# A change to a kernel

A Trainium2 kernel in raw Bass for eight cores. Each change is traced through the code before it is run; then its result is given, and at the end why.

## The inputs

From the reference program:

~~~python
D_MODEL = 1024
BATCH = 1
SEQ = 2048
DEPTH = 1
CHUNK = 64
WINDOW = 128
WIN_CHUNKS = WINDOW // CHUNK
A_HEADS = 8
A_KV_HEADS = 2
A_HEAD_DIM = 64
A_GROUP = A_HEADS // A_KV_HEADS
A_WIDTH = A_HEADS * A_HEAD_DIM
A_KV_WIDTH = A_KV_HEADS * A_HEAD_DIM
B_HEADS = 4
B_KEY_DIM = 64
B_VAL_DIM = 128
B_QK_WIDTH = B_HEADS * B_KEY_DIM
B_WIDTH = B_HEADS * B_VAL_DIM
B_GATE_RANK = 16
B_GATE_NORM = 16.0
N_BRANCHES = 2
RMS_EPS = 1e-6
NEG_INF = -1e30
SPLIT_SIZES = (A_WIDTH, A_KV_WIDTH, A_KV_WIDTH, A_WIDTH,
               B_QK_WIDTH, B_QK_WIDTH, B_WIDTH, B_WIDTH,
               B_GATE_RANK, N_BRANCHES * D_MODEL)
D_IN = (A_WIDTH + 2 * A_KV_WIDTH + A_WIDTH + 2 * B_QK_WIDTH + 2 * B_WIDTH
        + B_GATE_RANK + N_BRANCHES * D_MODEL)
kernel_name = "hybrid_swa_sink_gla_adaln"
_drawn_inputs = setup_inputs
def setup_inputs(seed: int = 0) -> dict:
    key = jax.random.key(seed)
    ks = jax.random.split(key, 14)
    f32 = jnp.float32
    x = jax.random.normal(ks[0], (BATCH, SEQ, D_MODEL), f32)
    c = jax.random.normal(ks[1], (BATCH, D_MODEL), f32)
    ada_w = jax.random.normal(ks[2], (DEPTH, D_MODEL, 3 * D_MODEL), f32) * (0.5 * D_MODEL ** -0.5)
    ada_b = jax.random.normal(ks[3], (DEPTH, 3 * D_MODEL), f32) * 0.02
    norm_g = 1.0 + 0.02 * jax.random.normal(ks[4], (DEPTH, D_MODEL), f32)
    w_in = jax.random.normal(ks[5], (DEPTH, D_MODEL, D_IN), f32) * (D_MODEL ** -0.5)
    w_alpha = jax.random.normal(ks[6], (DEPTH, B_GATE_RANK, B_QK_WIDTH), f32) * (B_GATE_RANK ** -0.5)
    b_alpha = jax.random.normal(ks[7], (DEPTH, B_QK_WIDTH), f32) * 0.1
    sinks = jax.random.normal(ks[8], (DEPTH, A_HEADS), f32) * 0.5
    head_norm_g = 1.0 + 0.02 * jax.random.normal(ks[9], (DEPTH, B_VAL_DIM), f32)
    w_branch_a = jax.random.normal(ks[10], (DEPTH, A_WIDTH, D_MODEL), f32) * (A_WIDTH ** -0.5)
    w_branch_b = jax.random.normal(ks[11], (DEPTH, B_WIDTH, D_MODEL), f32) * (B_WIDTH ** -0.5)
    w_out = jax.random.normal(ks[12], (DEPTH, D_MODEL, D_MODEL), f32) * (D_MODEL ** -0.5)
    final_norm_g = 1.0 + 0.02 * jax.random.normal(ks[13], (D_MODEL,), f32)
    return {"x": x, "c": c, "ada_w": ada_w, "ada_b": ada_b, "norm_g": norm_g,
            "w_in": w_in, "w_alpha": w_alpha, "b_alpha": b_alpha, "sinks": sinks,
            "head_norm_g": head_norm_g, "w_branch_a": w_branch_a, "w_branch_b": w_branch_b,
            "w_out": w_out, "final_norm_g": final_norm_g}
def setup_inputs(seed=0):
    import zlib
    import numpy as np
    out = dict(_drawn_inputs(seed))
    spreads = {}
    factors = {'ada_b': 5.238,
     'norm_g': 8.0,
     'b_alpha': 8.0,
     'sinks': 8.0,
     'head_norm_g': 29.23,
     'final_norm_g': 7.645}
    for name, (base, spread) in spreads.items():
        noise = np.random.default_rng([zlib.crc32(name.encode()), seed]).standard_normal(out[name].shape)
        drawn = base * np.exp(spread * noise) if base else spread * noise
        out[name] = __import__('jax').numpy.asarray(drawn.astype(out[name].dtype))
    for name, factor in factors.items():
        out[name] = (out[name] * factor).astype(out[name].dtype)
    return out
~~~

## The kernel

This version passes the check below. Parts that the changes do not touch are left out, as marked.

~~~python
import numpy as np
import concourse.bass as bass
from concourse import mybir
CORES = 8
P = 128
D = 1024
SEQ = 2048
NT = SEQ // CORES
TB = NT // P
KB = D // P
HALO = 64
NTH = HALO + NT
CHUNK = 64
A_HEADS, A_GROUP, A_DIM = 8, 4, 64
WIN = 2 * CHUNK
UNITS = TB * 2
B_HEADS, B_K, B_V = 4, 64, 128
RANK = 16
KZ = B_HEADS * B_K + RANK
# ... lines 20 to 24 left out
PAIRS = BLOCKS // 2
PREFIX = BLOCKS - TB
OWN = PAIRS - 1
XT_RING, XT_MORE, XR_RING, XR_MORE, KZ_RING = 6, 2, 8, 2, 4
# ... lines 29 to 38 left out
LOW_RANK_AT = (0, 32, 64)
SUMMED_FROM = 3
LOW_RANK_ROWS = LOW_RANK_AT[2] + RANK + 1
# ... lines 42 to 44 left out
TABLES = dict(mod_b=24, norm_g=8, head_g=1, c=KB, ident=P, valid=BLOCKS, later=P, upto=P, suffix=P, chunks=2, dist=2 * WIN)
TABLES_FIRST = 24 + 8 + 1 + KB + P + BLOCKS
PIECES = ((0, 0, 512), (1, 0, 512), (0, 512, 512), (1, 512, 256), (1, 768, 256))
ORDER = [("kz", s) for s in range(BLOCKS)]
ORDER += [("qa", b) for b in range(4)] + [("k", 0), ("v", 0), ("qb", 0), ("qb", 1)]
ORDER += [("ga", 0), ("ga", 1), ("vb", 0), ("vb", 1), ("s", 0), ("s", 1), ("gb", 0), ("gb", 1)]
ORDER += [("zm", n) for n in range(16)]
# ... lines 52 to 61 stand in the diff
def build(nc, ada_t, x_rows, x_cols, x_own, wkz_in, w_in, w_alpha, sinks, final_g,
          tables_in, out):
    F32, F32R, I32 = mybir.dt.float32, mybir.dt.float32r, mybir.dt.int32
# ... lines 65 to 86 left out
    xr = place("xr", [P, XR_RING - XR_MORE, D])
    scan_keys_at = cursor[0]
    wkz_hi = place("wkz_hi", [P, KB, KZ], F32R)
    wkz_lo = place("wkz_lo", [P, KB, KZ], F32R)
# ... lines 91 to 97 left out
    xr_more = place("xr_more", [P, XR_MORE, D], at=w_lo_at + 4 * D * ROWS_MORE_SLOT)
# ... lines 99 to 138 left out
    wkz_raw = place("wkz_raw", [P, KB, KZ], at=early_at)
# ... lines 140 to 148 left out
    cursor[0] = max(cursor[0], early_at + size_of([P, KB, KZ]))
    lscr = place("lscr", [P, 2, 256])
# ... lines 151 to 156 left out
    kz = place("kz", [P, KZ_RING, 2, KZ])
    kz_own = place("kz_own", [P, 2, KZ])
# ... lines 159 to 161 left out
    earlier = place("earlier", [LOW_RANK_AT[1] + 1, 256], F32R)
    ksum = place("ksum", [P, 256])
    kz_row = place("kz_row", [P, KZ])
    rs_row = place("rs_row", [P, NTH])
    w_al = place("w_al", [LOW_RANK_ROWS, 256], F32R)
    zaT = place("zaT", [LOW_RANK_ROWS, 2, 2 * P], F32R)
# ... lines 168 to 171 left out
    ones = place("ones", [P, P])
# ... lines 173 to 187 left out
    mod_col, norm_col, half_g, c_col, ident, chunks, valid = (table[n] for n in ("mod_b", "norm_g", "head_g", "c", "ident", "chunks", "valid"))
# ... lines 189 to 201 left out
    bank = [nc.alloc_psum_tensor(f"bank{i}", [P, 512], F32) for i in range(8)]
    g_acc, c_acc, acc, z = bank[0:4], bank[4], bank[5:7], bank[7]
# ... lines 204 to 207 left out
    names = """first_loaded consts_loaded low_rank_loaded wkz_loaded xo_loaded final_loaded res_loaded stored
        tanh_c c_two_ready c_full_row c_ready cols_squared cols_added cols_summed scale_summed shift_summed gate_summed gscale_ready shift_ready
        wkz_hi_ready wkz_ready kzrow_full kzrow_ready masks_ready gate_full gate_row_ready
        xt_hi_ready xt_ready xr_squared seed_ready rs_ready rsrow_full rsrow_ready h_scaled h_hi_ready h_ready
        acc_full raw_read kz_ready w_al_cleared w_al_hi_ready w_al_ready zaT_full zaT_hi_ready zaT_ready z_full log_ready la_ready la_hi_ready la_lo_ready
# ... lines 213 to 219 left out
    (first_loaded, consts_loaded, low_rank_loaded, wkz_loaded, xo_loaded, final_loaded, res_loaded, stored, tanh_c, c_two_ready,
     c_full_row, c_ready, cols_squared, cols_added, cols_summed, scale_summed, shift_summed, gate_summed, gscale_ready,
     shift_ready, wkz_hi_ready, wkz_ready, kzrow_full, kzrow_ready, masks_ready, gate_full, gate_row_ready, xt_hi_ready,
     xt_ready, xr_squared, seed_ready, rs_ready, rsrow_full, rsrow_ready, h_scaled, h_hi_ready, h_ready, acc_full,
     raw_read, kz_ready, w_al_cleared, w_al_hi_ready, w_al_ready, zaT_full, zaT_hi_ready, zaT_ready, z_full, log_ready,
     la_ready, la_hi_ready, la_lo_ready, c_full, c_read, earlier_ready, kd_ready, g_done, g_read, ksum_ready, ksum_full,
# ... lines 226 to 234 left out
    xr_loaded = [sem(f"xr_loaded{i}") for i in range(XR_RING)]
    own_loaded = [sem(f"own_loaded{i}") for i in range(TB)]
    w_loaded = [sem(f"w_loaded{i}") for i in range(RING)]
    CONSTS = 2
    LOW_RANK_PARTS = 3
    def own(p):
# ... lines 241 to 246 stand in the diff
        r = s % n
        return more[:, r - n + n_more, :] if r >= n - n_more else main[:, r, :]
    def rows_of(s):
        return own_rows[:, s - PREFIX, :] if s >= PREFIX else in_ring(xr, xr_more, XR_RING, XR_MORE, s)
# ... lines 251 to 253 left out
        return in_ring(xt_raw, xt_raw_more, XT_RING, XT_MORE, s)
    def cols_low_of(s):
        return in_ring(xt_lo, xt_lo_more, XT_RING, XT_MORE, s)
    def cols_high_of(s):
        return in_ring(xt_hi, xt_hi_more, XT_RING, XT_MORE, s)
    def square_room(s):
        return xr[:, XR_RING - XR_MORE - 2 + s % 2, :]
    def rows_landed(s):
        return (own_loaded[s - PREFIX], 16) if s >= PREFIX else (xr_loaded[s % XR_RING], 16 * (s // XR_RING + 1))
    def key_bank(s):
        return g_acc[s - 2] if 2 <= s < KEY_LEAD else acc[s % 2]
    def la_of(p):
        return la_hi[:, p % 2], la_lo[:, p % 2]
    def kz_of(s):
        return kz_own[:, s % 2, :] if s >= PREFIX else kz[:, (s // 2) % KZ_RING, s % 2, :]
# ... lines 269 to 302 left out
    with block:
        @block.sync
        def _(sp):
            def ada(dst, group, tiles, loaded, i):
                k, n = tiles[i][0], len(tiles[i])
                sp.dma_start(dst[:, k:k + n, :], ada_t[8 * group + k:8 * group + k + n].rearrange("j p d -> p j d")
# ... lines 309 to 319 left out
            def cols(s):
                if XT_RING - XT_MORE <= s < XT_RING:
                    sp.wait_ge(scale_summed, KB)
                elif s >= XT_RING:
                    sp.wait_ge(acc_full, s - XT_RING + 1)
                sp.dma_start(cols_raw_of(s), x_cols[s]).then_inc(xt_loaded[s % XT_RING], 16)
            def rows(s):
                if XR_RING - XR_MORE - 2 <= s < XR_RING - XR_MORE:
                    sp.wait_ge(cols_summed, BY_COLUMN)
                elif XR_RING - XR_MORE <= s < XR_RING:
                    sp.wait_ge(shift_summed, KB)
                elif XR_RING <= s < PREFIX:
                    sp.wait_ge(g_done, s - XR_RING + 1)
                sp.dma_start(rows_of(s), x_rows[s]).then_inc(rows_landed(s)[0], 16)
            def quarter(q):
                if q < RING:
                    sp.wait_ge(shift_summed, KB)
                    if ROWS_MORE_SLOT <= q < ROWS_MORE_SLOT + XR_MORE:
                        sp.wait_ge(g_done, XR_RING)
# ... lines 339 to 344 left out
            cols(0)
            scale(2)
            cols(1)
            cols(2)
            scale(3)
            cols(3)
            scale(4)
            sp.dma_start(sink8, sinks.partition_broadcast(P)).then_inc(consts_loaded, 16)
            for at, n in zip(LOW_RANK_AT, (RANK + 1, RANK, RANK + 1)):
                sp.dma_start(w_al_raw[at:at + n, :], w_alpha[0:n, :]).then_inc(low_rank_loaded, 16)
            cols(4)
            shift_part(0)
            cols(5)
            shift_part(1)
            cols(6)
            shift_part(2)
            cols(7)
            shift_part(3)
            cols(8)
# ... lines 364 to 375 stand in the diff
            cols(12)
            cols(13)
            rows(8)
            rows(9)
            cols(14)
            rows(10)
            gate(1)
            cols(15)
            rows(11)
            for q in range(4):
                quarter(q)
            rows(12)
            rows(13)
# ... lines 389 to 404 left out
        def _(pool):
            T = nc.gpsimd.tensor_tensor
            pool.wait_ge(final_loaded, 16)
            for n, (i, c0, width) in enumerate(PIECES):
                cols = slice(c0, c0 + width)
                pool.wait_ge(res_ready, n + 1)
                T(product[:, i, cols], res[:, i, cols], final_row[:, cols], ALU.mult).then_inc(multiplied, 1)
        @block.tensor
        def _(pe):
            mm = nc.tensor.matmul
            def three(o, a_hi, a_lo, b_hi, b_lo, start, stop):
                mm(o, a_hi, b_hi, start=start, stop=False)
                mm(o, a_hi, b_lo, start=False, stop=False)
                return mm(o, a_lo, b_hi, start=False, stop=stop)
# ... lines 419 to 423 left out
            def key_terms(s, k):
                cols = slice(k * P, (k + 1) * P)
                return three(key_bank(s)[:, :KZ], cols_high_of(s)[:, cols], cols_low_of(s)[:, cols], wkz_hi[:, k, :], wkz_lo[:, k, :],
# ... lines 427 to 445 left out
            def spread_c():
                pe.wait_ge(c_two_ready, 1)
                for k in range(KB):
                    last = mm(g_acc[k // 4][:, (k % 4) * P:(k % 4 + 1) * P], c_two[:, k:k + 1].to_broadcast([P, P]), ident,
                              start=True, stop=True)
# ... lines 451 to 459 stand in the diff
                    last = mm(z[:, :KZ], shift[:, k:k + 1].to_broadcast([P, P]), wkz_raw[:, k, :], start=k == 0, stop=k == KB - 1)
                    if k == KB - 1:
# ... lines 462 to 473 stand in the diff
                    pe.wait_ge(w_al_ready, 1)
# ... lines 475 to 481 stand in the diff
                pe.wait_ge(la_lo_ready, p + 1)
                if p:
                    pe.wait_ge(c_read, p)
                else:
                    pe.wait_ge(rs_ready, 1)
                parts = (hi, lo)
                if p >= SUMMED_FROM:
                    pe.wait_ge(earlier_ready, p - SUMMED_FROM + 1)
                    n = LOW_RANK_AT[1] + 1
                    mm(c_acc[:].rearrange("p (i n) -> p i n", i=2), all_r[0:n, :], earlier[:].unsqueeze(1).to_broadcast([n, 2, 256]),
                       start=True, stop=False, skip_group_check=True)
                elif p:
                    for part in la_of(p - 1):
                        mm(c_acc[:], upto_r[:], part, start=False, stop=False, skip_group_check=True)
                        mm(c_acc[:, 0:256], all_r[:], part[:, 1], start=False, stop=False, skip_group_check=True)
                for part in parts:
                    mm(c_acc[:], later_r[:], part, start=p == 0 and part is hi, stop=False, skip_group_check=True)
                    last = mm(c_acc[:, 256:512], all_r[:], part[:, 0], start=False, stop=part is lo, skip_group_check=True)
                last.then_inc(c_full, 1)
            def outer(s):
                p, i = s // 2, s % 2
                pe.wait_ge(*rows_landed(s))
                if i == 0:
# ... lines 505 to 510 stand in the diff
                last.then_inc(g_done, 1)
            def rms_rows():
                pe.wait_ge(rs_ready, 1 + RMS_ORDER.index(OWN) + 1)
                pe.wait_ge(la_ready, 3)
                mm(z[:, 0:HALO], rs[:, 0:1].to_broadcast([P, P]), ident[:, P - HALO:P], start=True, stop=True)
                for i in range(TB):
                    last = mm(z[:, HALO + i * P:HALO + (i + 1) * P], rs[:, BLOCKS - 1 - i:BLOCKS - i].to_broadcast([P, P]), ident,
                              start=True, stop=True)
                last.then_inc(rsrow_full, 1)
            def gate_rows():
                pe.wait_ge(gate_summed, KB + 1)
                pe.wait_ge(state_ready, TB)
                for k in range(KB):
                    last = mm((ps_s, ps_x)[k // 4][:, (k % 4) * P:(k % 4 + 1) * P], gate_col[:, k:k + 1].to_broadcast([P, P]), ident,
# ... lines 525 to 540 left out
            def transposed(name, panel, c0, b_hi, b_lo, n, first, last_fill, ks=ALL, parts_ready=None):
                cols = slice(c0, c0 + P)
                return fill(name, panel, ks, first, last_fill,
                            lambda o, k, wh, wl, st, sp_: three(o[:, :n], wh[:, cols], wl[:, cols], b_hi[:, k, -n:], b_lo[:, k, -n:], st, sp_),
                            parts_ready)
            def by_token(name, panel, a_hi, a_lo, t0, first, last_fill, c0=0, n=512, parts_ready=None):
                rows, cols = slice(t0, t0 + P), slice(c0, c0 + n)
                return fill(name, panel, ALL, first, last_fill,
                            lambda o, k, wh, wl, st, sp_: three(o[:, :n], a_hi[:, k, rows], a_lo[:, k, rows], wh[:, cols], wl[:, cols], st, sp_),
                            parts_ready)
            def own_chunk_sums():
                pe.wait_ge(c_read, OWN)
                pe.wait_ge(la_ready, PAIRS)
                mm(ps_t[1][:], suffix, la_own[:], start=True, stop=True)
                for hp in range(2):
                    for i in range(TB):
                        a = hp * 4 + 2 * i
                        last = mm(ps_t[0][:, a:a + 2], la_own[:, TB - 1 - i, hp * P:(hp + 1) * P], chunks, start=True, stop=True)
                last.then_inc(cum_full, 1)
            def key_sum():
                pe.wait_ge(ksum_ready, 1)
                pe.wait_ge(g_read, 4)
                mm(ps_x[:, 0:256], ones[:], ksum[:], start=True, stop=True).then_inc(ksum_full, 1)
            def evacuated(name):
                pe.wait_ge(acc_free[FILL[name] % 2], freed(name))
            def v_transpose():
                evacuated(("v", 0))
                pe.wait_ge(g_read, 4)
                for c2 in range(2):
                    for i in range(TB):
                        at = i * P + c2 * CHUNK
                        last = nc.tensor.transpose(ps_o[:, (c2 * TB + i) * P:(c2 * TB + i + 1) * P], vT[:, at:at + WIN], ident)
                last.then_inc(vT_full, 1)
            def scores(u):
# ... lines 575 to 582 left out
                rows = slice(g * A_DIM, (g + 1) * A_DIM)
                for j in range(A_GROUP):
                    for c2 in range(2):
                        at = i * P + c2 * CHUNK
                        last = mm(ps_s[c2 * CHUNK:(c2 + 1) * CHUNK, j * WIN:(j + 1) * WIN], qT[rows, j, at:at + CHUNK],
                                  kT[rows, at:at + WIN], start=True, stop=True)
                last.then_inc(scores_full, 1)
            def transpose_probs(u):
# ... lines 591 to 597 left out
                for j in range(A_GROUP):
                    last = nc.tensor.transpose(ps_p[u % 2][:, j * P:(j + 1) * P], probs[:, u % 2, j, :], ident)
                last.then_inc(ptrans_full, 1)
            def attend(u):
# ... lines 602 to 608 left out
                for j in range(A_GROUP):
                    for c2 in range(2):
                        queries = slice(c2 * CHUNK, (c2 + 1) * CHUNK)
                        last = mm(ps_y[queries, j * A_DIM:(j + 1) * A_DIM], probsT[:, u % 2, j, queries],
                                  v_win[:, c2, i, vc], start=True, stop=True)
                last.then_inc(pv_full, 1)
            def y_transpose(n):
# ... lines 616 to 623 left out
                for i in range(TB):
                    last = nc.tensor.transpose(ps_t[n % 2][:, i * P:(i + 1) * P], src[:, i, (n % 4) * P:(n % 4 + 1) * P], ident)
                last.then_inc(yT_full, 1)
            def key_values(i):
# ... lines 628 to 635 left out
                for c2 in range(2):
                    rows = slice(c2 * CHUNK, (c2 + 1) * CHUNK)
                    for hd in range(B_HEADS):
                        hp, low = hd // 2, hd % 2
                        last = mm((ps_s, ps_x)[c2][low * B_K:(low + 1) * B_K, hp * P:(hp + 1) * P],
                                  kz_own[rows, TB - 1 - i, hd * B_K:(hd + 1) * B_K], vb[rows, i, hd * B_V:(hd + 1) * B_V],
                                  start=True, stop=True)
                last.then_inc(kv_full, 1)
            def read_state(i):
# ... lines 645 to 651 left out
                for c2 in range(2):
                    tok = slice(i * P + c2 * CHUNK, i * P + (c2 + 1) * CHUNK)
                    for hd in range(B_HEADS):
                        hp, low = hd // 2, hd % 2
                        rows = slice(low * B_K, (low + 1) * B_K)
                        last = mm((ps_o, ps_y)[low][c2 * CHUNK:(c2 + 1) * CHUNK, hp * B_V:(hp + 1) * B_V],
                                  qbT[rows, hp, tok], state[rows, 2 * i + c2 + 1, hp * P:(hp + 1) * P], start=True, stop=True)
# ... lines 659 to 683 left out
                    i, c0, width = PIECES[n]
                    by_token(name, P_OUT[c0 // 512], m_hi, m_lo, i * P, i == 0, False, c0 % 512, width,
                             (m_ready, [k + 1 for k in ALL]) if n == 0 else None)
# ... lines 687 to 693 stand in the diff
                outer(2 * p - 2)
                second()
                outer(2 * p - 1)
            pe.wait_ge(first_loaded, 16)
            spread_c()
            keys_first()
            keys(4)
# ... lines 701 to 708 stand in the diff
            keys(8)
# ... lines 710 to 721 stand in the diff
            scan_step(5, lambda: own_fill("qa", 0), lambda: own_fill("qa", 1))
            scan_step(6, lambda: own_fill("qa", 2), lambda: own_fill("qa", 3))
            scan_step(OWN, lambda: own_fill("k", 0), lambda: own_fill("v", 0))
# ... lines 725 to 749 left out
        def _(dve):
            V = nc.vector
            steps = [0]
            def link(ins):
                ins.then_inc(dve_step, 1)
                steps[0] += 1
                dve.wait_ge(dve_step, steps[0])
            def rsqrt(out_, sq, n, m, a):
                link(V.tensor_scalar(m, sq, 1.0 / n, EPS, ALU.mult, ALU.add))
                V.tensor_scalar(out_.bitcast(I32), m.bitcast(I32), -0.5, float(RSQRT_MAGIC), ALU.mult, ALU.add)
                link(V.tensor_scalar(a, m, -0.5, None, ALU.mult))
                for _ in range(3):
                    link(V.tensor_tensor(m, out_, out_, ALU.mult))
                    link(V.tensor_tensor(m, m, a, ALU.mult))
                    link(V.scalar_tensor_tensor(out_, m, 1.5, out_, ALU.add, ALU.mult))
# ... lines 765 to 771 left out
            def scale_of(i):
# ... lines 773 to 778 left out
                link(V.tensor_tensor(gscale[:, these], mod[:, 8 + k:8 + k + n], mod_col[:, 8 + k:8 + k + n], ALU.add))
# ... lines 780 to 796 left out
            def gate_done():
                dve.wait_ge(gate_summed, KB)
                link(V.tensor_tensor(gate_col, gate_col, mod_col[:, 16:24], ALU.add))
                V.tensor_scalar(gate_col, gate_col, 0.5, None, ALU.mult).then_inc(gate_summed, 1)
            def add_squares(s):
                dve.wait_ge(cols_squared, s + 1)
                sq = square_room(s)
                link(V.tensor_tensor(sq[:, 0:512], sq[:, 0:512], sq[:, 512:1024], ALU.add))
                link(V.tensor_tensor(sq[:, 0:256], sq[:, 0:256], sq[:, 256:512], ALU.add))
                V.tensor_tensor(sq[:, 0:128], sq[:, 0:128], sq[:, 128:256], ALU.add).then_inc(cols_added, 1)
            def rms(p, order, sums_of, n=2):
# ... lines 808 to 810 left out
                link(V.tensor_scalar(m, sums_of[:, these], 1.0 / D, EPS, ALU.mult, ALU.add))
                link(V.tensor_tensor(t, y, y, ALU.mult))
                link(V.scalar_tensor_tensor(t, t, -0.5, m, ALU.mult, ALU.mult))
                link(V.scalar_tensor_tensor(y, t, 1.5, y, ALU.add, ALU.mult))
                link(V.tensor_tensor(root[:, these], y, m, ALU.mult))
                V.tensor_tensor(root[:, these], root[:, these], valid[:, these], ALU.mult).then_inc(rs_ready, 1)
            def cols_low(s):
                dve.wait_ge(xt_hi_ready, s + 1)
                if s < BY_COLUMN:
                    dve.wait_ge(cols_squared, s + 1)
                V.tensor_tensor(cols_low_of(s), cols_raw_of(s), cols_high_of(s).bitcast(F32), ALU.subtract).then_inc(xt_ready, 1)
# ... lines 822 to 832 left out
            def rms_first():
                dve.wait_ge(cols_summed, BY_COLUMN)
                rms(0, 1, c_acc, BY_COLUMN)
                dve.wait_ge(rs_ready, 1)
            def rms_pair(p):
                order = RMS_ORDER.index(p)
                dve.wait_ge(xr_squared, 2 * order + 2)
                rms(p, order + 2, ssq_x)
                dve.wait_ge(rs_ready, order + 2)
            V.memset(ones[:], 1.0)
            V.memset(eps_col, EPS)
            V.memset(zaT[:].bitcast(F32), 1.0)
            V.memset(w_al[:].bitcast(F32), 0.0).then_inc(w_al_cleared, 1)
# ... lines 846 to 854 left out
            cols_low(0)
            scale_of(2)
            key_weights_low(2)
            cols_low(1)
            cols_low(2)
            scale_of(3)
            key_weights_low(3)
            cols_low(3)
# ... lines 863 to 865 left out
            cols_low(4)
            shift_of(0)
            add_squares(1)
            cols_low(5)
            shift_of(1)
            dve.wait_ge(low_rank_loaded, 16 * LOW_RANK_PARTS)
            dve.wait_ge(w_al_hi_ready, 1)
            low = slice(LOW_RANK_AT[2], LOW_RANK_ROWS)
# ... lines 874 to 883 stand in the diff
            V.tensor_copy(later_r[:], later)
            V.tensor_copy(upto_r[:], upto)
            V.tensor_scalar(sink8, sink8, SINK_SCALE, None, ALU.mult)
            V.tensor_scalar(half_g, half_g, 0.5, None, ALU.mult).then_inc(masks_ready, 1)
            def keys_final(s):
                if 2 <= s < KEY_LEAD:
                    dve.wait_ge(acc_full, s + 1)
                    raw = key_bank(s)[:, :KZ]
                else:
                    dve.wait_ge(raw_read, raw_count(s))
                    raw = kz_of(s)
# ... lines 895 to 908 stand in the diff
                hi, lo = la_of(p)
                V.tensor_tensor(lo, la[:], hi.bitcast(F32), ALU.subtract).then_inc(la_lo_ready, 1)
            def weighted_keys(p):
                dve.wait_ge(c_read, p + 1)
                if p >= 2:
                    dve.wait_ge(g_done, 2 * p - 2)
                for i in range(2):
                    s = 2 * p + i
                    last = V.scalar_tensor_tensor(kd_of(p)[:, i, :], kz_of(s)[:, 0:256], rs[:, s:s + 1], weight[:, i, :], ALU.mult, ALU.mult)
                last.then_inc(kd_ready, 1)
            def sum_so_far(p):
                dve.wait_ge(c_full, p + 1)
                link(V.scalar_tensor_tensor(earlier_sum[:], c_acc[0:1, 256:512], 16.0, la[0:1, 1, :], ALU.mult, ALU.add))
                link(V.tensor_copy(earlier[0:1, :], earlier_sum[:]))
                low = LOW_RANK_AT[1]
                V.tensor_tensor(earlier[low:low + 1, :], earlier_sum[:], earlier[0:1, :].bitcast(F32), ALU.subtract).then_inc(earlier_ready, 1)
            def key_totals(p):
                dve.wait_ge(kd_ready, p + 1)
                for i in range(2):
                    s = 2 * p + i
                    last = V.scalar_tensor_tensor(ksum[:], kd_of(p)[:, i, :], root[:, s:s + 1], ksum[:], ALU.mult, ALU.add)
                    if s < PREFIX - 1:
                        link(last)
                    else:
                        last.then_inc(ksum_ready, 1)
# ... lines 934 to 942 left out
                    w_low(q)
            dve.wait_ge(kzrow_full, 1)
            V.tensor_copy(kz_row[:], z[:, :KZ]).then_inc(kzrow_ready, 1)
# ... lines 946 to 978 stand in the diff
                if 2 * p + 9 < BLOCKS:
                    cols_low(2 * p + 9)
                if p < OWN:
                    log_decay_low(p)
                if p < 5:
                    rms_pair(p + 2) if p + 2 < OWN else None
# ... lines 985 to 1010 left out
            V.tensor_tensor(kz_own[:, :, 0:256], kz_own[:, :, 0:256], lscr[:], ALU.mult).then_inc(kb_ready, 1)
# ... lines 1012 to 1027 left out
            def bias_and_max(u):
# ... lines 1029 to 1038 left out
                link(V.tensor_reduce(out=maxs[:, u, :], in_=probs[:, b, :, :], op=ALU.max, axis=AX.X))
                link(V.tensor_tensor(maxs[:, u, :], maxs[:, u, :], sink8[:, 4 * g:4 * g + 4], ALU.max))
                V.tensor_tensor(esink[:, u, :], sink8[:, 4 * g:4 * g + 4], maxs[:, u, :], ALU.subtract)
                V.tensor_scalar(nmax[:, u, :], maxs[:, u, :], -1.0 / SINK_SCALE, None, ALU.mult).then_inc(negmax, 1)
            def denominators(u):
                dve.wait_ge(probs_ready, u + 1)
                link(V.tensor_tensor(sums[:, u, :], sums[:, u, :], esink[:, u, :], ALU.add))
                link(V.reciprocal(rden[:, u, :], sums[:, u, :]))
            def scale_and_gate(u):
# ... lines 1048 to 1051 left out
                for j in range(A_GROUP):
                    cols = slice((A_GROUP * g + j) * A_DIM, (A_GROUP * g + j + 1) * A_DIM)
                    last = V.scalar_tensor_tensor(ya[:, i, cols], ps_y[:, j * A_DIM:(j + 1) * A_DIM], rden[:, u, j:j + 1],
                                                  ya[:, i, cols], ALU.mult, ALU.mult)
# ... lines 1056 to 1060 left out
            def first_state(hp):
                a = full(("s", hp))
                for low in range(2):
                    rows = slice(low * B_K, (low + 1) * B_K)
                    last = V.tensor_copy(state[rows, 0, hp * P:(hp + 1) * P], a[rows, low * B_V:(low + 1) * B_V])
                last.then_inc(frees(("s", hp)), 1)
                dve.wait_ge(frees(("s", hp)), freed(("s", hp)))
            def update_state(i):
                dve.wait_ge(kv_full, i + 1)
                for c2 in range(2):
                    ch = 2 * i + c2
                    for hp in range(2):
                        cols = slice(hp * P, (hp + 1) * P)
                        last = V.scalar_tensor_tensor(state[:, ch + 1, cols], state[:, ch, cols], decay[:, hp * 4 + ch:hp * 4 + ch + 1],
# ... lines 1075 to 1113 left out
            def residual(n):
                i, c0, width = PIECES[n]
                cols = slice(c0, c0 + width)
# ... lines 1117 to 1121 left out
                V.tensor_tensor(scaled, full(("out", n))[:, :width], gate_row[:, cols], ALU.mult).then_inc(frees(("out", n)), 1)
                dve.wait_ge(frees(("out", n)), freed(("out", n)))
                V.tensor_tensor(res[:, i, cols], res[:, i, cols], scaled, ALU.add).then_inc(res_ready, 1)
# ... lines 1125 to 1133 left out
            def final_norm(i):
                y, m, a = rs_f[:, i:i + 1], rs_m[:, i:i + 1], rs_t[:, i:i + 1]
                V.tensor_scalar(y.bitcast(I32), m.bitcast(I32), -0.5, float(RSQRT_MAGIC), ALU.mult, ALU.add)
                link(V.tensor_scalar(a, m, -0.5, None, ALU.mult))
                for step in range(3):
                    link(V.scalar_tensor_tensor(m, y, a, y, ALU.mult, ALU.mult))
                    last = V.scalar_tensor_tensor(y, m, 1.5, y, ALU.add, ALU.mult)
                    if step < 2:
                        link(last)
# ... lines 1143 to 1213 left out
        def _(act):
            A = nc.scalar.activation
# ... lines 1216 to 1221 left out
            def link(ins):
                ins.then_inc(act_step, 1)
                steps[0] += 1
                act.wait_ge(act_step, steps[0])
            act.dma_start(ada_scale[:, 0:2, :], ada_t[8:10].rearrange("j p d -> p j d")).then_inc(scale_loaded[0], 16)
            act.wait_ge(first_loaded, 16)
            A(c_tanh, c_col, ACT.Tanh, scale=0.5).then_inc(tanh_c, 1)
            for half in range(2):
                act.wait_ge(c_full_row, half + 1)
                A(c_silu[:, half * 512:(half + 1) * 512], g_acc[half][:], ACT.Copy).then_inc(c_ready, 1)
# ... lines 1232 to 1237 stand in the diff
                A(cols_high_of(s), cols_raw_of(s), ACT.Copy).then_inc(xt_hi_ready, 1)
            def square(s):
                act.wait_ge(*rows_landed(s))
                before = SQUARE_ORDER.index(s)
                if before:
                    act.wait_ge(xr_squared, before)
                A(squares, rows_of(s), ACT.Square, accum_out=ssq_x[:, s:s + 1]).then_inc(xr_squared, 1)
            def rms_seed(p, sums_of, n=2):
                these = slice(2 * p, 2 * p + n)
                link(A(root[:, these], sums_of[:, these], ACT.Ln, scale=1.0 / D, bias=eps_col))
                A(rs[:, these], root[:, these], ACT.Exp, scale=-0.5).then_inc(seed_ready, 1)
            def seed_first():
                act.wait_ge(cols_summed, BY_COLUMN)
                rms_seed(0, c_acc, BY_COLUMN)
            def seed_pair(p):
                act.wait_ge(xr_squared, 2 * RMS_ORDER.index(p) + 2)
                rms_seed(p, ssq_x)
            def key_weights_high(i):
                act.wait_ge(wkz_loaded, 16)
                for k in SCALE_TILES[i]:
                    act.wait_ge(gscale_ready, k + 1)
                    A(wkz_hi[:, k, :], wkz_raw[:, k, :], ACT.Copy, scale=gscale[:, k:k + 1]).then_inc(wkz_hi_ready, 1)
            def low_rank_weights():
                act.wait_ge(low_rank_loaded, 16 * LOW_RANK_PARTS)
                act.wait_ge(w_al_cleared, 1)
                for at, n in zip(LOW_RANK_AT[:2], (RANK + 1, RANK)):
                    A(w_al[at:at + n, :], w_al_raw[at:at + n, :], ACT.Copy)
                low = slice(LOW_RANK_AT[2], LOW_RANK_ROWS)
# ... lines 1266 to 1272 stand in the diff
                act.wait_ge(acc_full, s + 1)
                if KZ_RING <= s // 2 < OWN:
                    act.wait_ge(kd_ready, s // 2 - KZ_RING + 1)
                A(kz_of(s), key_bank(s)[:, :KZ], ACT.Copy).then_inc(raw_read, 1)
            def w_high(q):
# ... lines 1278 to 1282 left out
                A(w_hi[:, q % RING], w_raw[:, q % RING], ACT.Copy).then_inc(w_hi_ready, 1)
            def splits(name):
                for q in splits_beside(*name):
                    w_high(q)
            def log_terms(p):
                act.wait_ge(z_full, p + 1)
# ... lines 1289 to 1295 stand in the diff
                act.wait_ge(la_ready, p + 1)
                if p >= 2:
                    act.wait_ge(c_full, p)
                hi, _ = la_of(p)
                A(hi, la[:], ACT.Copy).then_inc(la_hi_ready, 1)
            def weights(p):
                act.wait_ge(c_full, p + 1)
                if p:
                    act.wait_ge(kd_ready, p)
                A(weight[:].rearrange("p i n -> p (i n)"), c_acc[:], ACT.Exp).then_inc(c_read, 1)
            def queries(b):
                A(qT[:, b, :], full(("qa", b))[:, :NT], ACT.Copy).then_inc(frees(("qa", b)), 1)
            def own_high(ks):
                act.wait_ge(gate_summed, KB)
                for k in ks:
                    act.wait_ge(h_scaled, k + 1)
                    A(h_hi[:, k, :], h_raw[:, k, :], ACT.Identity, bias=shift[:, k:k + 1]).then_inc(h_hi_ready, 1)
            key_weights_high(0)
            key_weights_high(1)
            cols_high(0)
            cols_square(0)
            key_weights_high(2)
            cols_high(1)
            cols_high(2)
            cols_square(1)
# ... lines 1321 to 1366 stand in the diff
                if 2 * p + 6 < BLOCKS:
                    keys_raw(2 * p + 6)
                log_terms(p)
                if 2 * p + 9 < BLOCKS:
                    cols_high(2 * p + 9)
                if p < OWN:
                    log_decay_high(p)
                if p < 5 and p + 2 < OWN:
                    square(2 * p + 4)
                    square(2 * p + 5)
                    seed_pair(p + 2)
# ... lines 1378 to 1391 left out
            def own_decays():
                act.wait_ge(cum_full, 1)
                A(lscr[:].rearrange("p i n -> p (i n)"), ps_t[1][:], ACT.Exp)
                A(decay, ps_t[0][:, 0:8], ACT.Exp).then_inc(decay_ready, 1)
            def scan_high(t):
                act.wait_ge(gt_plain_ready, t + 1)
                A(gt_hi[:, 2 * t:2 * t + 2], gt[:, 2 * t:2 * t + 2], ACT.Copy).then_inc(gt_hi_ready, 1)
            def exponentials(u):
                act.wait_ge(negmax, u + 1)
                for j in range(A_GROUP):
                    pr = probs[:, u % 2, j, :]
                    A(pr, pr, ACT.Exp, bias=nmax[:, u, j:j + 1], scale=1.0 / SINK_SCALE, accum_out=sums[:, u, j:j + 1])
                A(esink[:, u, :], esink[:, u, :], ACT.Exp, scale=1.0 / SINK_SCALE).then_inc(probs_ready, 1)
            def probs_read(u):
# ... lines 1406 to 1408 left out
                A(probsT[:, u % 2].rearrange("p j q -> p (j q)"), ps_p[u % 2][:], ACT.Copy).then_inc(ptrans_read, 1)
            def gate_tanhs(kind, n):
                A(tmp[:, n, :], full((kind, n))[:], ACT.Tanh, scale=0.5).then_inc(gate_tanh, 1)
            def values(i):
                A(vb[:, i, :], full(("vb", i))[:], ACT.Copy).then_inc(frees(("vb", i)), 1)
            def own_queries(n):
                A(qbT[:, n, :], full(("qb", n))[:, :NT], ACT.Copy, scale=B_K ** -0.5).then_inc(frees(("qb", n)), 1)
            def y_high(n):
                act.wait_ge(yT_full, n + 1)
                A(y_hi[:, n, :], ps_t[n % 2][:, :NT], ACT.Identity, scale=0.5 if n < 4 else half_g).then_inc(yT_hi_ready, 1)
            def output_squares(i):
# ... lines 1420 to 1422 left out
                for hd in range(B_HEADS):
                    hp, low = hd // 2, hd % 2
                    last = A(tmp2[:, hd * B_V:(hd + 1) * B_V], (ps_o, ps_y)[low][:, hp * B_V:(hp + 1) * B_V], ACT.Square,
                             accum_out=ssq_o[:, i * 4 + hd:i * 4 + hd + 1])
                last.then_inc(o_squared, 1)
            def merge_gate(n):
                panel, b = n // 4, n % 4
                dst = (gate_a, gate_b)[panel % 2]
                A(dst[:, 4 * (panel // 2) + b, :], full(("zm", n))[:, :NT], ACT.Tanh, scale=0.5).then_inc(frees(("zm", n)), 1)
            splits(("k", 0))
            act.wait_ge(g_done, PREFIX)
            for k in range(4, KB):
                last = A(gt[:, k, :], g_part(k), ACT.Copy, scale=gscale[:, k:k + 1])
# ... lines 1436 to 1489 left out
            for n in range(KB):
# ... lines 1491 to 1494 left out
                A(m_hi[:, n, :], tmp[:, n % 2, :NT], ACT.Copy).then_inc(m_hi_ready, 1)
            def piece_squares(n):
# ... lines 1497 to 1500 left out
                A(squares_out[:, :width], res[:, i, c0:c0 + width], ACT.Square, accum_out=ssq_f[:, n:n + 1]).then_inc(res_squared, 1)
            def second_half(i):
                act.wait_ge(rs_final, i + 1)
                act.wait_ge(multiplied, len(PIECES) if i else 3)
                A(product[:, i, 512:], product[:, i, 512:], ACT.Copy, scale=rs_f[:, i:i + 1]).then_inc(result_ready2, 1)
# ... lines 1506 to 1514 left out
def shape_constants(core):
    r = np.arange(P)
    ident = np.eye(P, dtype=np.float32)
# ... lines 1518 to 1530 left out
def kernel(x, c, ada_w, ada_b, norm_g, w_in, w_alpha, b_alpha, sinks, head_norm_g,
# ... lines 1532 to 1548 left out
    weights = [("wkz", wkz), ("w_panels", w_panels), ("w_alpha", np.concatenate([w_alpha, b_alpha[None]], axis=0)), ("sinks", sinks),
# ... lines 1550 to 1566 left out
~~~

## The check

Each version is built for the chip and then run in the instruction-level simulator with its race detector on. The run must end, and the outputs must be finite and agree with the reference within bounds. A version can fail by a data race, a semaphore race, a deadlock, NaN or inf, wrong values, a read of memory that it has not written, or a refusal by the build. The simulator fills memory that was never written with NaN and refuses most reads of bytes that still belong to an earlier tile.

## Change 1, to the kernel above

~~~diff
--- before.py
+++ after.py
@@ -52,10 +52,10 @@
 ORDER += [("br", n) for n in range(16)]
 ORDER += [("out", n) for n in range(len(PIECES))]
 FIRST_KEYS = 4
-BY_COLUMN = 2
+BY_COLUMN, BY_TREE = 4, 2
 EARLY_SPLITS = range(4)
 LATE_SPLITS = range(4, RING)
-RMS_ORDER = [1, 2, 3, OWN, 4, 5, 6]
+RMS_ORDER = [2, 3, OWN, 4, 5, 6]
 SQUARE_ORDER = [2 * p + i for p in RMS_ORDER for i in range(2)]
 BLOCK_ORDER = [*range(PREFIX - 1, -1, -1), *range(BLOCKS - 1, PREFIX - 1, -1)]
 FILL = {name: f for f, name in enumerate(ORDER)}
@@ -241,6 +241,8 @@
         return p == OWN
     def g_part(k):
         return g_acc[k // 2][:, (k % 2) * 256:(k % 2 + 1) * 256]
+    def logits(p):
+        return g_acc[0] if p == 1 else z
     def raw_count(s):
         return s + 1 if s < 2 else s - 3
     def in_ring(main, more, n, n_more, s):
@@ -364,12 +366,14 @@
             sp.dma_start(tables[:, TABLES_FIRST:], tables_in[:, TABLES_FIRST:]).then_inc(consts_loaded, 16)
             shift_part(4)
             cols(9)
-            for s in (2, 3, 0, 1, 4, 5):
+            for s in (0, 1, 4, 5):
                 rows(s)
             cols(10)
+            rows(2)
+            rows(3)
+            cols(11)
             for s in (6, 7, *range(PREFIX, BLOCKS)):
                 rows(s)
-            cols(11)
             sp.wait_ge(xr_squared, SQUARE_ORDER.index(BLOCKS - 1) + 1)
             sp.dma_start(h_raw[:], x_own).then_inc(xo_loaded, 16)
             gate(0)
@@ -451,9 +455,14 @@
                     if k % 4 == 3:
                         last.then_inc(c_full_row, 1)
             def column_sums():
-                for s in range(BY_COLUMN):
+                for s in range(BY_TREE):
                     pe.wait_ge(cols_added, s + 1)
                     mm(c_acc[:, s:s + 1], square_room(s)[:, 0:P], ones[:, 0:1], start=True, stop=True).then_inc(cols_summed, 1)
+            def column_sum(s):
+                pe.wait_ge(cols_squared, s + 1)
+                for k in range(KB):
+                    last = mm(c_acc[:, s:s + 1], square_room(s)[:, k * P:(k + 1) * P], ones[:, 0:1], start=k == 0, stop=k == KB - 1)
+                last.then_inc(cols_summed, 1)
             def key_shift(ks):
                 for k in ks:
                     pe.wait_ge(shift_ready, k + 1)
@@ -462,12 +471,12 @@
                         last.then_inc(kzrow_full, 1)
             def za_transpose(p):
                 pe.wait_ge(kz_ready, 2 * p + 2)
-                if p:
-                    pe.wait_ge(la_ready, p)
+                if p >= 2:
+                    pe.wait_ge(la_ready, p if p > 2 else 1)
                 if p == 3:
                     pe.wait_ge(rsrow_ready, 1)
                 for i in range(2):
-                    last = nc.tensor.transpose(z[0:RANK, i * P:(i + 1) * P], kz_of(2 * p + i)[:, 256:KZ], ident)
+                    last = nc.tensor.transpose(logits(p)[0:RANK, i * P:(i + 1) * P], kz_of(2 * p + i)[:, 256:KZ], ident)
                 last.then_inc(zaT_full, 1)
             def decay_logits(p):
                 if p == 0:
@@ -475,7 +484,7 @@
                 pe.wait_ge(zaT_hi_ready, 2 * p + 2)
                 pe.wait_ge(zaT_ready, p + 1)
                 for i in range(2):
-                    last = mm(z[:, i * 256:(i + 1) * 256], zaT[:, p % 2, i * P:(i + 1) * P], w_al[:], start=True, stop=True)
+                    last = mm(logits(p)[:, i * 256:(i + 1) * 256], zaT[:, p % 2, i * P:(i + 1) * P], w_al[:], start=True, stop=True)
                 last.then_inc(z_full, 1)
             def decay_sums(p):
                 hi, lo = la_of(p)
@@ -505,6 +514,7 @@
                     pe.wait_ge(kd_ready, p + 1)
                 if s == 0:
                     pe.wait_ge(kz_ready, KEY_LEAD)
+                    pe.wait_ge(la_ready, 2)
                 for k in range(KB):
                     last = mm(g_part(k), rows_of(s)[:, k * P:(k + 1) * P], kd_of(p)[:, i, :], start=s == 0, stop=s == PREFIX - 1,
                               skip_group_check=True)
@@ -687,7 +697,8 @@
             def scan_step(p, first, second):
                 if p == 3:
                     rms_rows()
-                decay_sums(p - 1)
+                if p > 2:
+                    decay_sums(p - 1)
                 za_transpose(p)
                 first()
                 decay_logits(p)
@@ -701,8 +712,10 @@
             column_sums()
             key_shift((0,))
             keys(5)
+            column_sum(2)
             key_shift((1, 2))
             keys(6)
+            column_sum(3)
             key_shift((3, 4))
             keys(7)
             key_shift((5, 6))
@@ -710,12 +723,13 @@
             key_shift((7,))
             pe.wait_ge(masks_ready, 1)
             za_transpose(0)
+            za_transpose(1)
             decay_logits(0)
+            decay_logits(1)
             keys(9)
             decay_sums(0)
-            za_transpose(1)
-            decay_logits(1)
             outer(0)
+            decay_sums(1)
             outer(1)
             for p in range(2, 5):
                 scan_step(p, lambda: keys(2 * p + 6), lambda: keys(2 * p + 7))
@@ -874,10 +888,10 @@
             V.tensor_tensor(w_al[low, :], w_al_raw[low, :], w_al_hi[low, :].bitcast(F32), ALU.subtract).then_inc(w_al_ready, 1)
             V.tensor_scalar(all_r[:], ones[:], 1.0 / 16.0, None, ALU.mult)
             cols_low(6)
-            rms_first()
             shift_of(2)
             cols_low(7)
             shift_of(3)
+            rms_first()
             cols_low(8)
             shift_of(4)
             dve.wait_ge(consts_loaded, 16 * CONSTS)
@@ -895,14 +909,14 @@
                 V.scalar_tensor_tensor(kz_of(s), raw, rs[:, s:s + 1], kz_row[:], ALU.mult, ALU.add).then_inc(kz_ready, 1)
             def low_rank(p):
                 dve.wait_ge(zaT_hi_ready, 2 * p + 1)
-                V.tensor_tensor(zaT[LOW_RANK_AT[1]:LOW_RANK_AT[1] + RANK, p % 2, :], z[0:RANK, 0:2 * P],
+                V.tensor_tensor(zaT[LOW_RANK_AT[1]:LOW_RANK_AT[1] + RANK, p % 2, :], logits(p)[0:RANK, 0:2 * P],
                                 zaT[0:RANK, p % 2, :].bitcast(F32), ALU.subtract).then_inc(zaT_ready, 1)
             def log_decay(p):
                 dve.wait_ge(log_ready, p + 1)
                 dst = la_own if own(p) else la
                 if p and not own(p):
                     dve.wait_ge(la_hi_ready, p)
-                V.scalar_tensor_tensor(dst[:].rearrange("p i n -> p (i n)"), z[:], 0.0, lscr[:].rearrange("p i n -> p (i n)"),
+                V.scalar_tensor_tensor(dst[:].rearrange("p i n -> p (i n)"), logits(p)[:], 0.0, lscr[:].rearrange("p i n -> p (i n)"),
                                        ALU.min, ALU.subtract).then_inc(la_ready, 1)
             def log_decay_low(p):
                 dve.wait_ge(la_hi_ready, p + 1)
@@ -946,33 +960,36 @@
             dve.wait_ge(kzrow_ready, 1)
             keys_final(0)
             keys_final(1)
-            low_rank(0)
-            cols_low(9)
-            rms_pair(1)
             keys_final(2)
             keys_final(3)
+            low_rank(0)
+            low_rank(1)
+            cols_low(9)
             log_decay(0)
             log_decay_low(0)
-            low_rank(1)
+            log_decay(1)
+            weighted_keys(0)
+            log_decay_low(1)
+            key_totals(0)
             rms_pair(2)
             keys_final(4)
             keys_final(5)
-            weighted_keys(0)
-            key_totals(0)
-            log_decay(1)
             cols_low(10)
-            log_decay_low(1)
+            weighted_keys(1)
+            key_totals(1)
             rms_pair(3)
             keys_final(6)
             keys_final(7)
+            cols_low(11)
             rms_pair(OWN)
-            cols_low(11)
             for p in range(2, PAIRS):
                 low_rank(p)
-                weighted_keys(p - 1)
+                if p > 2:
+                    weighted_keys(p - 1)
                 if SUMMED_FROM <= p < OWN:
                     sum_so_far(p - 1)
-                key_totals(p - 1)
+                if p > 2:
+                    key_totals(p - 1)
                 if 2 * p + 8 < BLOCKS:
                     cols_low(2 * p + 8)
                 log_decay(p)
@@ -1232,6 +1249,8 @@
             nc.scalar.preload_act_table_set("natural_log_exp_and_others")
             def cols_square(s):
                 act.wait_ge(xt_loaded[s % XT_RING], 16)
+                if s >= 2:
+                    act.wait_ge(cols_summed, s - 1)
                 A(square_room(s), cols_raw_of(s), ACT.Square).then_inc(cols_squared, 1)
             def cols_high(s):
                 act.wait_ge(xt_loaded[s % XT_RING], 16 * (s // XT_RING + 1))
@@ -1266,7 +1285,7 @@
                 A(w_al_hi[low, :], w_al_raw[low, :], ACT.Copy).then_inc(w_al_hi_ready, 1)
             def low_rank_high(p):
                 act.wait_ge(zaT_full, p + 1)
-                A(zaT[0:RANK, p % 2, :], z[0:RANK, 0:2 * P], ACT.Copy).then_inc(zaT_hi_ready, 1)
+                A(zaT[0:RANK, p % 2, :], logits(p)[0:RANK, 0:2 * P], ACT.Copy).then_inc(zaT_hi_ready, 1)
                 act.wait_ge(zaT_hi_ready, 2 * p + 1)
                 A(zaT[LOW_RANK_AT[2]:LOW_RANK_AT[2] + RANK, p % 2, :], zaT[0:RANK, p % 2, :].bitcast(F32), ACT.Copy).then_inc(zaT_hi_ready, 1)
             def keys_raw(s):
@@ -1289,7 +1308,7 @@
                 if p >= 1:
                     act.wait_ge(la_ready, p)
                 flat = lscr[:].rearrange("p i n -> p (i n)")
-                link(A(flat, z[:], ACT.Abs))
+                link(A(flat, logits(p)[:], ACT.Abs))
                 link(A(flat, flat, ACT.Exp, scale=-1.0))
                 A(flat, flat, ACT.Ln, bias=1.0).then_inc(log_ready, 1)
             def log_decay_high(p):
@@ -1321,46 +1340,47 @@
             key_weights_high(3)
             cols_high(3)
             key_weights_high(4)
+            cols_square(2)
             cols_high(4)
             low_rank_weights()
+            cols_square(3)
             cols_high(5)
             keys_raw(0)
             keys_raw(1)
-            seed_first()
             cols_high(6)
             cols_high(7)
             keys_raw(6)
+            seed_first()
             cols_high(8)
             keys_raw(7)
+            cols_high(9)
             low_rank_high(0)
-            cols_high(9)
-            square(2)
-            square(3)
-            seed_pair(1)
+            low_rank_high(1)
             log_terms(0)
             log_decay_high(0)
-            low_rank_high(1)
+            log_terms(1)
+            weights(0)
+            log_decay_high(1)
             square(4)
             square(5)
             seed_pair(2)
-            weights(0)
-            log_terms(1)
             cols_high(10)
-            log_decay_high(1)
+            weights(1)
             keys_raw(8)
             keys_raw(9)
             square(6)
             square(7)
             seed_pair(3)
+            cols_high(11)
             square(PREFIX)
             square(PREFIX + 1)
             seed_pair(OWN)
-            cols_high(11)
             for p in range(2, PAIRS):
                 if p == 3:
                     act.wait_ge(rsrow_full, 1)
                     A(rs_row[:], z[:, :NTH], ACT.Copy).then_inc(rsrow_ready, 1)
-                weights(p - 1)
+                if p > 2:
+                    weights(p - 1)
                 low_rank_high(p)
                 if 2 * p + 8 < BLOCKS:
                     cols_high(2 * p + 8)
~~~

### Trace

**Step 1. The hunks, in order.**
- Constants: `BY_COLUMN` goes 2 to 4, `BY_TREE = 2` is new, and `RMS_ORDER` loses pair 1. Every user of these names changes meaning.
- `logits(p)`: pair 1 uses `g_acc[0]`, the others `z`.
- SP: rows reordered to 0, 1, 4, 5, then `cols(10)`, rows 2 and 3, `cols(11)`, then 6, 7 and the own rows.
- PE `column_sums` runs over `BY_TREE`; new `column_sum(s)` makes eight matmuls into `c_acc[:, s:s+1]`.
- PE `za_transpose`, `decay_logits`: `logits(p)`, with changed `la_ready` waits.
- PE `outer`: at s == 0 it also waits `la_ready` 2.
- PE `scan_step` skips `decay_sums(1)` at p = 2; the prologue is reordered.
- DVE: `rms_first` moves later; `low_rank` and `log_decay` use `logits(p)`; the prologue is reordered.
- ACT: `cols_square(s)` waits `cols_summed` s - 1 for s >= 2; calls for s = 2 and 3 are added; `log_terms` and `low_rank_high` use `logits(p)`; the prologue is reordered.

**Step 2. Who else reads `BY_COLUMN`?** Printed users:
- `rows(s)` for s = 4, 5: `sp.wait_ge(cols_summed, BY_COLUMN)`, now 4.
- `rms_first` and `seed_first`: wait `cols_summed` 4, width 4.
- `cols_low(s)`, which the diff does not touch: `if s < BY_COLUMN: dve.wait_ge(cols_squared, s + 1)`.

So `cols_low(2)` now waits `cols_squared` 3 and `cols_low(3)` waits 4. Before the change neither waited on squares. Does ACT deliver these squares early enough?

**Step 3. ACT up to the third square.** The order, with the unchanged printed calls and the last hunk, is: `key_weights_high(0)`, `(1)`, `cols_high(0)`, `cols_square(0)`, `key_weights_high(2)`, `cols_high(1)`, `cols_high(2)`, `cols_square(1)`, `key_weights_high(3)`, `cols_high(3)`, `key_weights_high(4)`, `cols_square(2)`. Each square increments `cols_squared` by one, so the count stays at 2 until `cols_square(2)` completes. Before that, ACT must pass `key_weights_high(3)` and `(4)`, each with `act.wait_ge(gscale_ready, k + 1)` for the columns of its tile, and then `act.wait_ge(cols_summed, 1)`.

**Step 4. DVE up to that point.** Its unchanged printed order is `cols_low(0)`, `scale_of(2)`, `key_weights_low(2)`, `cols_low(1)`, `cols_low(2)`, `scale_of(3)`, `key_weights_low(3)`, `cols_low(3)`, three lines left out, `cols_low(4)`, `shift_of(0)`, `add_squares(1)`.

At `cols_low(2)` DVE stands on `cols_squared` >= 3. `scale_of(3)`, which computes `gscale[:, these]` for tile 3, is behind it on the same in-order queue. ACT stands at `key_weights_high(3)` for that `gscale_ready`. The line that increments `gscale_ready` is left out, but it can only follow the scale that `scale_of(3)` produces. DVE waits for ACT's third square and ACT waits for DVE's tile 3: a cycle.

**Step 5. Does the cycle hang on the unseen increment?** A second path is tested. Suppose ACT passed to `cols_square(2)`. It then needs `cols_summed` 1, which PE gives in `column_sums()` after `pe.wait_ge(cols_added, 1)`. PE calls it after `keys_first()` and `keys(4)`. `key_terms(s, k)` takes `cols_low_of(s)` as an operand, so keys 2, 3 and 4 need the output of `cols_low(2)`, `(3)` and `(4)`. The PE waits themselves are left out, yet without them those reads would race. So `cols_square(2)` needs `cols_summed` 1, which needs `keys(4)`, which needs `cols_low(2)`, which needs `cols_square(2)`. This closes independently of `gscale_ready`.

`add_squares(0)` is in left-out lines. Wherever it stands, the path through `keys(4)` remains.

**Step 6. Can another increment lift `cols_squared` to 3?** The only printed increment is `.then_inc(cols_squared, 1)` in `cols_square`, called for 0, 1, 2 and 3. ACT's printed sequence from `key_weights_high(0)` to the hunk has no gap. Nothing releases DVE; the finding stands.

**Step 7. The reused bank, `logits(1)`.** Is key 2 still in `g_acc[0]` when `za_transpose(1)` writes it? The transpose waits `kz_ready` 4, and `keys_final(2)`, which reads that bank, is the third increment. The next writer after `decay_logits(1)`, `outer(0)`, waits `la_ready` 2, after `log_decay(1)` has read the bank. That use is ordered.

**Step 8. The square rooms.** `square_room(s)` is `xr[:, 4 + s % 2]`, so squares 2 and 3 reuse rooms 0 and 1. Waiting `cols_summed` 1 and 2 puts the overwrite after the tree sum's matmul read. Rows 4 and 5, which land in those slots, wait `cols_summed` 4. Ordered.

**Step 9. Counts of `rs_ready`.** `rms_first` gives 1, pair 2 gives 2 (index 0, order + 2), pair 3 gives 3, OWN gives 4. `rms_rows` waits 1 + 2 + 1 = 4. `SQUARE_ORDER` is 4, 5, 6, 7, 14, 15, then 8 on, and ACT's calls follow it. SP waits `xr_squared` 6 before `h_raw`, with rows 14 and 15 issued ahead. These agree.

**Step 10. The `la` buffer.** `log_decay(1)` overwrites `la` after `log_decay_low(0)` read it on the same queue, and it waits `la_hi_ready` 1 for ACT's read. In the old order `decay_sums(0)` stood between them; now queue order alone holds it. The Trainium skill's VectorE page says the next op does not start until the pipe empties, though it warns that this does not make a read after a write safe. Here the write follows a read, so the warning does not reach it. This place is never met anyway, since DVE stops at `cols_low(2)`.

**Step 11. Weighing.** The met fault is the untouched guard in `cols_low`, whose bound moved with `BY_COLUMN` while the squares 2 and 3 sit far later on ACT, behind work that needs DVE to go on. It does not depend on timing: every schedule stops with DVE at `cols_squared` 3, ACT at `gscale_ready` and PE starved of column lows. Steps 7 to 10 add no earlier fault. The forecast is a run that stops in deadlock near the start.

Verdict before the run: it deadlocks (chance of passing: 3 in 100).

### Result

The version deadlocked.

~~~text
DeadlockException: Deadlock detected!
simulate(): machine quiescent with 12 timeline(s) still parked — deadlock:
  Core 0: DVE waits for ACT, ACT waits for DVE.
  Core 0: DVE is stuck at I-2515 (TensorTensor, kernel.py:835): cols_squared (Sem112) is 2 and must be >= 3. ACT I-3426 (Activation, kernel.py:1254) would add 1, but comes 5 instructions after I-3418, where ACT is stuck; 1 more instruction would add to it.
  Core 0: ACT is stuck at I-3418 (Activation, kernel.py:1278): gscale_ready (Sem118) is 6 and must be >= 7. DVE I-2521 (TensorScalarPtr, kernel.py:794) would add 1, but comes 3 instructions after I-2515, where DVE is stuck; 1 more instruction would add to it.
  Core 0: PL is stuck at I-319 (EventSemaphore, just before kernel.py:415): final_loaded (Sem105) is 0 and must be >= 16. SP I-278 (DMACopy, kernel.py:401) would add 16, but comes 76 instruction
~~~

## Trying a fix

Steps 2 to 4 found this: DVE I-2515 is `cols_low(2)` with `cols_squared` 2 of 3, and ACT I-3418 is `key_weights_high(3)` with `gscale_ready` 6 of 7. Squares 2 and 3 must precede those weights, in rooms that need no earlier sum.

~~~diff
--- before.py
+++ after.py
@@ -260,5 +260,5 @@
         return in_ring(xt_hi, xt_hi_more, XT_RING, XT_MORE, s)
     def square_room(s):
-        return xr[:, XR_RING - XR_MORE - 2 + s % 2, :]
+            return xr[:, XR_RING - XR_MORE - 2 + s if s < BY_TREE else s, :]
     def rows_landed(s):
         return (own_loaded[s - PREFIX], 16) if s >= PREFIX else (xr_loaded[s % XR_RING], 16 * (s // XR_RING + 1))
@@ -1250,6 +1250,4 @@
             def cols_square(s):
                 act.wait_ge(xt_loaded[s % XT_RING], 16)
-                if s >= 2:
-                    act.wait_ge(cols_summed, s - 1)
                 A(square_room(s), cols_raw_of(s), ACT.Square).then_inc(cols_squared, 1)
             def cols_high(s):
@@ -1338,11 +1336,11 @@
             cols_high(2)
             cols_square(1)
+            cols_square(2)
             key_weights_high(3)
             cols_high(3)
+            cols_square(3)
             key_weights_high(4)
-            cols_square(2)
             cols_high(4)
             low_rank_weights()
-            cols_square(3)
             cols_high(5)
             keys_raw(0)
~~~

Each square now needs only its load, so neither cycle remains, nor the one in which `cols_square(2)` held back `cols_high(4)`. Rooms 2 and 3 of `xr` are refilled after `rows(4)` has waited for `cols_summed` 4. The risks are an unseen early tenant of those rooms and the rearranged scan, which the first run never reached. Chance of passing: 70 in 100.

The patched version failed with a data race.

~~~text
RaceCondition: Single-core race (core 0)
WRITE(la_92) without proper synchronization with prior op READ(la_92) which is DVE instruction #83, but this WRITE is only synchronized with DVE instructions through #82.
Prior Instruction I-2623 : DVE TensorTensor wait:S[la_hi_ready]>=1 out=[dt.float32r@la_lo_94_set:[[1024, 128], [1, 512]]] in=[dt.float32@la_92_set:[[512, 128], [1, 512]], dt.float32@la_hi_93_set:[[1024, 128], [1, 512]]] op=AluOpType.subtract  update:S[la_lo_ready]++1
[cut]
~~~

### A second try, on top of the first

The first deadlock is gone, and a race that it hid shows. The prior reader of `la_92` is I-2623, DVE #83, the subtract in `log_decay_low(p)` that waits `la_hi_ready` 1 and so has p = 0. The text after it is cut. The next write of `la` is `log_decay(1)`, which the change put directly behind that subtract; its waits, `log_ready` 2 and `la_hi_ready` 1, cover DVE only through #82. The second proves only ACT's read. Before, `low_rank(1)`, `rms_pair(2)` and other steps with waits lay between. Step 10's claim that queue order holds this reuse fails. The writer needs `la_lo_ready` >= p, since each `log_decay_low` adds one after its read. Placed inside `log_decay`, the wait covers every pair that reuses `la`; `la_own` needs none.

~~~diff
--- before.py
+++ after.py
@@ -917,4 +917,5 @@
                 if p and not own(p):
                     dve.wait_ge(la_hi_ready, p)
+                    dve.wait_ge(la_lo_ready, p)
                 V.scalar_tensor_tensor(dst[:].rearrange("p i n -> p (i n)"), logits(p)[:], 0.0, lscr[:].rearrange("p i n -> p (i n)"),
                                        ALU.min, ALU.subtract).then_inc(la_ready, 1)
~~~

`log_decay_low(p - 1)` stands before `log_decay(p)` on the same queue and already waits for what it needs, so the count p always arrives and no cycle forms. The `la_hi`, `lscr`, `zaT`, `weight` and `kd_of` reuses recount as ordered. What remains is a further fault in the rearranged scan or in left-out placements, which the race may have hidden. Chance of passing: 80 in 100.

The patched version passed the check.

The passing run confirms both cures together, in the simulator and not on a chip. `cols_low` keeps its guard. The given-up part is the reuse of two rooms behind `cols_summed`. The first cause says "must precede those weights"; square 3 follows `key_weights_high(3)` and precedes only `key_weights_high(4)`. That rooms 2 and 3 have no other early tenant rests on left-out lines and on this run. The wait on `la_hi_ready` in `log_decay` is redundant, because `log_decay_low(p - 1)` waits for the same count earlier on the same queue. `rows(2)` and `rows(3)` could carry their own `cols_summed` wait; only their place behind `rows(4)` and `rows(5)` protects them.

## Why change 1 failed

A wait on an in-order queue can be met only if its increment needs nothing queued behind it. In the kernel before the change the guard in `cols_low` reached only s = 0 and 1, whose squares precede `key_weights_high(3)`.

The dropped `act.wait_ge(cols_summed, s - 1)` would have closed another loop: the moved `cols_square(3)` would need `cols_summed` 2, hence `add_squares(1)`, queued on DVE behind `cols_low(3)`, which needs that square. Separate rooms, 4, 5, 2 and 3, make the drop safe.

The second fault has its own rule: a compute write that reuses a buffer waits, itself or through an earlier wait on its queue, for a count given after its last read, on its own engine too, where an explicit drain would also do. Before the change, the waits of the steps between supplied that. The race detector reported this fault; no wrong value from it is shown.

A chip would hang at the first fault too: the Trainium skill's PSUM page calls the ScalarE and VectorE queues strict FIFO, and no increment can arrive. Pool's wait on `final_loaded` is a consequence.

The trace in hindsight. Step 4 decided the first fault, after step 2 found the widened guard and step 3 placed the squares; these hold. The unprinted `gscale_ready` increment in step 4 is settled by the message. Step 5's second loop rested on left-out PE waits and was not run alone.

Step 10 saw the overwrite of `la` and closed it on queue order, from one sentence of the VectorE page, which adds that a next op that is not held starts earlier. The run after the first try reported a race exactly there, so the step needed a counted wait. The patched version waits for `la_lo_ready`. Step 8's account of shared rooms no longer describes the patched version, where squares 2 and 3 have rooms of their own.

To carry over. When a constant that bounds a loop grows, look up every untouched guard that uses it, and for each wait it newly switches on, check that the incrementing engine reaches its increment without needing anything queued behind that wait. When steps are moved, check that each buffer reused by a compute write still has a wait before that write that covers its last read, directly or through other waits, on one engine too, where an explicit drain would also do.
